# A change to a kernel

A Trainium2 kernel in raw Bass. Each change is traced through the code before it is run; then its result is given, and at the end why.

## The inputs

From the reference program:

~~~python
D_MODEL = 1024
BATCH = 1
SEQ = 1024
DEPTH = 1
DEC_BATCH = 8
DEC_SEQ = 4
PAST_LEN = 4096
PAGE_SIZE = 128
LRU_WIDTH = 768
LRU_BLOCKS = 12
LRU_BLOCK = LRU_WIDTH // LRU_BLOCKS
CONV_W = 4
RG_C = 8.0
SSM_WIDTH = 512
SSM_GROUP = 16
SSM_GROUPS = SSM_WIDTH // SSM_GROUP
SSM_STATE = 64
ATTN_HEADS = 12
HEAD_DIM = 64
ATTN_WIDTH = ATTN_HEADS * HEAD_DIM
DILATED_GROUPS = ((128, 1), (512, 4), (2048, 16))
W_MAX = max(w for w, _ in DILATED_GROUPS)
Q_BLOCK = 128
N_BRANCH = 3
D_FF = 4 * D_MODEL
IN_COLS = LRU_WIDTH + SSM_WIDTH + 3 * ATTN_WIDTH + N_BRANCH * D_MODEL
SPLITS = (LRU_WIDTH, LRU_WIDTH + SSM_WIDTH, LRU_WIDTH + SSM_WIDTH + ATTN_WIDTH,
          LRU_WIDTH + SSM_WIDTH + 2 * ATTN_WIDTH, LRU_WIDTH + SSM_WIDTH + 3 * ATTN_WIDTH)
RMS_EPS = 1e-6
NEG_INF = -1e30
kernel_name = 'hybrid_rglru_s5_dilated_attn_decode_step'
~~~

The reference program's inputs, by name, type and shape:

~~~text
x_prompt: float32 [1, 1024, 1024]
x_sample: float32 [8, 4, 1024]
state_conv: float32 [1, 8, 3, 768]
state_lru: float32 [1, 8, 768]
state_ssm_re: float32 [1, 8, 32, 64]
state_ssm_im: float32 [1, 8, 32, 64]
cache_k: float32 [1, 8, 2048, 12, 64]
cache_v: float32 [1, 8, 2048, 12, 64]
norm_pre_mix: float32 [1, 1024]
norm_post_mix: float32 [1, 1024]
norm_pre_mlp: float32 [1, 1024]
norm_post_mlp: float32 [1, 1024]
w_in: float32 [1, 1024, 6656]
conv_w: float32 [1, 4, 768]
conv_b: float32 [1, 768]
lru_wr: float32 [1, 12, 64, 64]
lru_br: float32 [1, 12, 64]
lru_wi: float32 [1, 12, 64, 64]
lru_bi: float32 [1, 12, 64]
lru_lambda: float32 [1, 768]
ssm_lambda_re: float32 [1, 32, 64]
ssm_lambda_im: float32 [1, 32, 64]
ssm_log_dt: float32 [1, 32]
ssm_b_re: float32 [1, 32, 64, 16]
ssm_b_im: float32 [1, 32, 64, 16]
ssm_c_re: float32 [1, 32, 16, 64]
ssm_c_im: float32 [1, 32, 16, 64]
ssm_d: float32 [1, 32, 16]
glu_w: float32 [1, 512, 1024]
glu_b: float32 [1, 1024]
w_proj_a: float32 [1, 768, 1024]
w_proj_b: float32 [1, 512, 1024]
w_proj_c: float32 [1, 768, 1024]
w_out: float32 [1, 1024, 1024]
mlp_w1: float32 [1, 1024, 4096]
mlp_w2: float32 [1, 4096, 1024]
~~~

## The kernel

This version passes the check below. Parts that the changes do not touch are left out, as marked.

~~~python
from contextlib import ExitStack
import numpy as np
import concourse.bass as bass
from concourse import mybir
F32 = mybir.dt.float32
F32R = mybir.dt.float32r
ALU = mybir.AluOpType
ACT = mybir.ActivationFunctionType
P = 128
D = 1024
KD = D // P
T = 1024
NB, TS = 8, 4
NS = NB * TS
N = T + NS
NBLK, BLK = 3, (T + NS) // 3
LRU, S5W, AW, DFF = 768, 512, 768, 4096
HEADS, HD = 12, 64
HP = HEADS // 2
CW = 4
G, GC, NST = 32, 16, 64
J = G // 2
L = 8
C = T // L
EPS = 1e-6
W_MAX = 2048
GROUPS = ((128, 1), (512, 4), (2048, 16))
NEAR = 512
# ... lines 29 to 35 left out
T_U, T_XA, T_Q, T_K, T_V = S5W // P, LRU // P, HP, HP, HP
T_GATE = 3 * KD
T_IN = T_U + T_XA + T_Q + T_K + T_V + T_GATE
K_B = S5W // P
# ... lines 40 to 45 left out
P_GLU = T_IN // 2
# ... lines 47 to 53 left out
UPS = list(range(2, NCH))
SUPER = [1, 2, 3, 0]
T_NAMES = ["11", "t1", "t2", "22", "t3", "21", "t4"]
# ... lines 57 to 59 left out
E_DOWN = NP * len(UPS)
# ... lines 61 to 69 left out
OWN_HIGH = KD + 4
UP_HIGH = [1, 2, 4, 5]
AFTER = [[], [], [0], [1, 2], [3], [4, 5], [6], [7]]
R_XA, R_Q, R_K, R_V = 0, T_XA, T_XA + T_Q, T_XA + T_Q + T_K
T_KEEP = T_XA + T_Q + T_K + T_V
S5_JS = [(0, 3), (3, 3), (6, 3), (9, 3), (12, 2), (14, 2)]
S5_N = len(S5_JS)
# ... lines 77 to 83 stand in the diff
S5_STEPS += [None, ("out", S5_N - 1), None, ("s5_end", 0), ("first_loads", 0)]
LRU_TICK, LRU_STEP = 25 * NT + 1, 12
LRU_STEPS = {0: ["conv0"], 1: ["conv1"], 2: ["lru_load"], 3: ["gate_r"], 5: ["gate_s"], 6: ["decay0"], 7: ["decay1"],
             8: ["decay2", "root"], 9: ["gate_i"], 10: ["scan0"], 11: ["scan1", "scan2", "lru_store"]}
QUADS, ROUNDS = NB // 4, HP * NB // 4
S_TICK, S_STEP = 28 * NT, 6
S_STEPS = {0: ["scores"], 1: ["exp", "k_load"], 2: ["p_turn"], 4: ["values"], 5: ["o_turn", "v_load"]}
SIDE = {SIDE0 * NT + _n: [_step] for _n, _step in enumerate(S5_STEPS) if _step}
SIDE[23 * NT] = [("qk_load", 0)]
SIDE[25 * NT] = [("queries", 0)]
SIDE[28 * NT + 1] = [("vn_load", 0)]
SIDE[29 * NT] = [("v_turn", 0)]
for _r in range(ROUNDS):
    for _n, _names in S_STEPS.items():
        SIDE.setdefault(S_TICK + S_STEP * _r + _n, []).extend((_x, _r) for _x in _names)
for _t in range(T_XA):
    for _n, _names in LRU_STEPS.items():
        SIDE.setdefault(LRU_TICK + LRU_STEP * _t + _n, []).extend((_x, _t) for _x in _names)
SIDE.setdefault(S_TICK + S_STEP * (ROUNDS - 2) + 3, []).append(("pair_load", 0))
SIDE.setdefault(S_TICK + S_STEP * (ROUNDS - 1) + 3, []).append(("bias_load", 0))
# ... lines 104 to 140 left out
def wait(eng, sem, value):
    if isinstance(value, int) and value <= 0:
        return
    eng.wait_ge(sem, value)
# ... lines 145 to 154 left out
        per = self.n - n0
# ... lines 156 to 172 left out
def hybrid_layer(nc, t):
    v, s, pe = nc.vector, nc.scalar, nc.tensor
    with ExitStack() as ctx:
        def sem(name):
            return ctx.enter_context(nc.semaphore(name))
        def sems(name, n):
            return [sem(f"{name}{i}") for i in range(n)]
        def own(name, shape, dt=F32):
            return ctx.enter_context(nc.sbuf_tensor(name, shape, dt))
        w_raw = own("w_raw", [P, 2, KD * P])
        w_hi = own("w_hi", [P, 2, KD, P], F32R)
        w_lo = own("w_lo", [P, 2, KD, P], F32R)
        zeros = own("zeros", [P, KD * P // 2])
        stage = own("stage", [P, 2, N])
        ident = own("ident", [P, P])
        ones = own("ones", [P, P])
        gains = own("gains", [P, 4, KD])
        glu_b = own("glu_b", [P, 2, K_B])
        lam = own("lam", [P, T_XA])
        lru_k = own("lru_k", [P, T_XA])
        sp = own("sp", [P, 5, T_XA])
        ROW = 4 * N
        AREA = 2 * KD * ROW
# ... lines 196 to 199 left out
        def at(area, off, name, shape, dt=F32):
            start, size = areas[area]
            assert off + 4 * int(np.prod(shape[1:])) <= size, name
            return nc.alloc_sbuf_tensor_at(name, shape, dt, offset=start + off)
        op_hi = at("A", 0, "op_hi", [P, KD, N], F32R)
        op_lo = at("A", AREA // 2, "op_lo", [P, KD, N], F32R)
        hid_hi = at("B", 0, "hid_hi", [P, 2 * FCH, N], F32R)
        hid_lo = at("B", AREA // 2, "hid_lo", [P, 2 * FCH, N], F32R)
        acc = at("R", 0, "acc", [P, KD, N])
        resid = at("A", 0, "resid", [P, KD, N])
        mop_hi, mop_lo = hid_hi, hid_lo
        def weight_slot(off, name):
# ... lines 212 to 218 stand in the diff
        mix_sum = at("A", AREA // 2 + 2 * ROW + 4 * (KD + 2) * BLK, "mix_sum", [P, BLK])
        pre_rs = at("A", AREA // 2 + 2 * ROW + 4 * (KD + 3) * BLK, "pre_rs", [P, BLK])
        mix_rs, mix_rstd, mix_tmp = (stage[:, 0, n * BLK:(n + 1) * BLK] for n in range(3))
        pre_sq, pre_sum = [stage[:, 1, n * BLK:(n + 1) * BLK] for n in range(2)], stage[:, 1, 2 * BLK:]
        relu_t = at("A", 4 * ROW, "relu_t", [P, 2, N])
        def piece(q):
            return slice(q * BLK, (q + 1) * BLK)
# ... lines 226 to 271 left out
        h_d = nc.dram_tensor("tmp_h", (NP * len(SUPER), P, FCH * HALF), F32, kind="Internal").ap()
        hp_d = nc.dram_tensor("tmp_hp", (2, P, N), F32, kind="Internal").ap()
# ... lines 274 to 305 left out
            return 3 * q + 1 if q else 2
        def even_summed(q):
            return 3 * q + 5
        class NormTiles:
            def __init__(self, area, name):
                self.sq = at(area, AREA // 2, name + "_sq", [P, 2, N])
                self.sum = at(area, AREA // 2 + 2 * ROW, name + "_sum", [P, N])
# ... lines 313 to 318 stand in the diff
        glu_src = [stage[:, 0], stage[:, 1], prod_t[:, 0], prod_t[:, 1]]
        rx = at("BR", 0, "rx", [P, 2, J, L + 1, GC])
        ph = at("BR", 18432, "ph", [P, 2, J, C])
        wt = at("BR", 34816, "wt", [P, 2, J, L, GC])
        wtt = at("BR", 34816, "wtt", [P, 2, J, P])
        toep = at("BR", 51200, "toep", [P, 2, 6, P])
        uch = at("BR", 57344, "uch", [P, 2, 6, C + 2 * NB])
        kpad = at("BR", 64256, "kpad", [GC, 6, 7 * GC + P])
# ... lines 327 to 336 left out
        s5_in = at("BR", 92608, "s5_in", [P, 3, J])
# ... lines 338 to 342 left out
        s5_t = own("s5_t", [P, 24, J])
# ... lines 344 to 360 left out
        bias = at("BR", 14336, "bias", [P, T])
# ... lines 362 to 370 left out
        pts = at("BR", 53888, "pts", [P, KT + 1, P])
        so = at("BR", 57984, "so", [P, P])
        sq32 = at("BR", 58496, "sq32", [P, HP, NB, 32])
        qkvs = at("BR", 64640, "qkvs", [P, 3, HP, NS])
        vnew = at("BR", 66944, "vnew", [NS, HP, P])
        sbias = at("BR", 70016, "sbias", [P, NK])
# ... lines 377 to 383 stand in the diff
            return ap.rearrange("p (b n) -> p b n", b=4)
        o_11 = [stage[:, 0], pre_rstd[:]]
        rstd_ps, own_ps = (ps[:, n, 0:LAST_B] for n in (7, 4))
        total_ps = [ps[:, n, 0:LAST_B] for n in (5, 6)]
        def blocks(ap):
            return ap.rearrange("p (b n) -> p b n", b=NBLK)
        def pset(b):
            return ps[:, 3 * b:3 * b + 3, 0:BLK]
        w_loaded = sems("w_loaded", 2)
        w_split = sems("w_split", 2)
        w_zero, w_half = sem("w_zero"), sem("w_half")
        mm_ready = sems("mm_ready", 2)
        mm_free = sems("mm_free", 2)
        act_own, dve_own = sem("act_own"), sem("dve_own")
        stored = sems("stored", 2)
        const_in, s5_par_in = sem("const_in"), sem("s5_par_in")
        x_in = sems("x_in", KD)
        class NormSems:
            def __init__(self, name, tiles):
                self.t = tiles
                self.sq = sem(name + "_sq")
                self.added = sem(name + "_added")
                self.sum = sem(name + "_sum")
                self.rs = sem(name + "_rs")
                self.h = sem(name + "_h")
                if name in ("n_in", "n_pre"):
                    self.hi = sem(name + "_hi")
                    self.lo = sem(name + "_lo")
        n_in = NormSems("n_in", t_in)
        n_mix, n_pre, n_ff = (NormSems(x, t_late) for x in ("n_mix", "n_pre", "n_ff"))
        a5, d5, d5p = sem("a5"), sem("d5"), sem("d5p")
        s5_turned, s5_wtt, s5_taps, s5_kpad, s5_v, s5_v_read, s5_us, s5_st, s5_out, s5_y = (
            sem("s5_" + x) for x in ("turned", "wtt", "taps", "kpad", "v", "v_read", "us", "st", "out", "y"))
# ... lines 417 to 422 left out
        lru_xc, lru_mm, lru_sig, lru_u, lru_sq, lru_h = (
            sem("lru_" + x) for x in ("xc", "mm", "sig", "u", "sq", "h"))
        lam_e, lam_a = sem("lam_e"), sem("lam_a")
# ... lines 426 to 430 left out
        qk_in, vn_in, tab_in = sem("qk_in"), sem("vn_in"), sem("tab_in")
# ... lines 432 to 486 left out
        u_rows, u_new = scratch_rows(t["u_d"])
        y_rows, y_new = scratch_rows(t["y5_d"])
        def by_group(x):
            return x.rearrange("(t c) g n -> c t g n", c=GC)
        def u_stored(n):
            return 16 * (U_DMAS * min(n, T_U // 2) + max(n - T_U // 2, 0))
        block = ctx.enter_context(nc.Block())
        @block.sync
        def _(sy):
            def weights(i):
                for b in range(2):
                    wait(sy, w_split[b], i)
                    src = t["w"].rearrange("(i b) p k -> i b p k", b=2)
                    src = src[i, b] if isinstance(i, int) else src[bass.ds(i, 1), b].rearrange("a p k -> p (a k)")
                    sy.dma_start(w_raw[:, b], src).then_inc(w_loaded[b], 16)
# ... lines 502 to 520 stand in the diff
            sy.wait_ge(us_zero, 1)
            sy.dma_start(s0[:], t["s0"]).then_inc(s0_in, 16)
            for b in range(2):
                sy.wait_ge(stored[b], u_stored(T_U // 2))
            new = u_new.rearrange("(g c) n -> c g n", c=GC)
            for a in range(2):
                for tau in range(TS):
                    row = (a * TS + tau) * GC
                    sy.dma_start(us[row:row + GC, a], new[:, :, tau * NB:(tau + 1) * NB]).then_inc(us_in, 16)
            def u_load(c):
                j0, nj = S5_JS[c]
                wait(sy, s5_out, c - 1)
                sy.dma_start(uch[:, c % 2, 0:2 * nj, NB:NB + C], u_rows[:, 2 * j0:2 * (j0 + nj)]).then_inc(ug_in[c % 2], 16)
            def toep_load(c):
# ... lines 535 to 537 left out
                for tau in range(L):
                    off = (L - 1 - tau) * GC
                    sy.dma_start(toep[tau * GC:(tau + 1) * GC, c % 2, 0:2 * nj], kpad[:, 0:2 * nj, off:off + P]).then_inc(toep_in[c % 2], 16)
            def y_store(c):
# ... lines 542 to 545 left out
                for tau in range(TS):
                    sy.dma_start(y_new.rearrange("(g c) n -> c g n", c=GC)[:, g, tau * NB:(tau + 1) * NB],
                                 yg[tau * GC:(tau + 1) * GC, 0:2 * nj, 0:NB]).then_inc(yd_out, 16)
            def lru_load(m):
# ... lines 550 to 552 left out
                for dst, src in ((lru_x[:, CW - 1:], t["keep"][R_XA + m, :, 0:T]),
# ... lines 554 to 557 left out
                    sy.dma_start(dst, src).then_inc(lru_in[m % 2], 16)
# ... lines 559 to 575 left out
            def sp_step(name, n):
# ... lines 577 to 582 left out
                elif name == "s5_end":
# ... lines 584 to 587 left out
                    sy.wait_ge(yd_out, 16 * S5_N * (1 + TS))
                    sy.wait_ge(s5_out, S5_N)
                elif name == "first_loads":
# ... lines 591 to 593 left out
                    for g in range(4):
                        sy.dma_start(sbias[32 * g:32 * g + 2 * TS, 0:NCK], t["sbias"][0:2 * TS]).then_inc(tab_in, 16)
                        sy.dma_start(nbias[32 * g:32 * g + 2 * TS], t["nbias"][0:2 * TS, g:NB:4]).then_inc(tab_in, 16)
                    for u in range(4):
                        v_unit(u)
                elif name == "qk_load":
                    for b in range(2):
                        sy.wait_ge(stored[b], u_stored((T_U + R_V) // 2))
# ... lines 602 to 606 left out
                elif name == "vn_load":
                    for b in range(2):
                        sy.wait_ge(stored[b], u_stored((T_U + T_KEEP) // 2))
# ... lines 610 to 624 left out
                elif name == "bias_load":
                    sy.wait_ge(sa_s, ROUNDS)
                    sy.dma_start(bias[:], t["bias"]).then_inc(bias_in, 16)
# ... lines 628 to 638 left out
            for b in range(2):
                sy.wait_ge(stored[b], u_stored(T_IN // 2))
# ... lines 641 to 746 left out
            def t_store(g, name):
# ... lines 748 to 752 left out
                src = o_11[g % 2] if name == "11" else o_t[name]
# ... lines 754 to 757 left out
            sy.wait_ge(w_split[0], P_MLP + 4)
            up_quad(0, "11")
            plain_store(5)
            sy.wait_ge(w_split[1], P_MLP + 4)
# ... lines 762 to 806 left out
            def job_load(c):
# ... lines 808 to 812 left out
                for name in ("22", "12", "11", "21"):
                    src = hp_d[c] if name == "12" else h_d[T_NAMES.index(name)][:, c * N:(c + 1) * N]
                    sy.dma_start(j_t[name], src).then_inc(j_in.sem, 16)
# ... lines 816 to 819 left out
            for n in range(len(SUPER)):
                for i in range(NP):
# ... lines 822 to 838 left out
                    if n + 1 < len(SUPER):
                        w0, l0 = 4 * len(UPS) + 8 * n, E_DOWN + 2 * NP * n
# ... lines 841 to 866 left out
                        sy.wait_ge(y_done, rows_added(q, k + 1))
                    sy.dma_start(t["y"][:, k, last_piece(q)], res_rows[k][:, last_piece(q)]).then_inc(y_out, 16)
            sy.wait_ge(y_out, 16 * KD * LAST_P)
        @block.gpsimd
        def _(pool):
            pool.memset(zeros[:], 0.0).then_inc(w_zero, 1)
# ... lines 873 to 880 stand in the diff
                hi, lo = (w.rearrange("p k m -> p (k m)") for w in (to or (w_hi[:, b], w_lo[:, b])))
                pool.tensor_tensor(hi.rearrange("p (a m) -> p a m", a=2), w_raw[:, b].rearrange("p (a m) -> p a m", a=2), zeros[:].unsqueeze(1).broadcast_to([P, 2, KD * P // 2]), ALU.add).then_inc(w_half, 1)
                pool.wait_ge(w_half, 2 * i + (b + 1 - skip))
                pool.tensor_tensor(lo, w_raw[:, b], hi.bitcast(F32), ALU.subtract).then_inc(w_split[b], 1)
            def pair(i, before, uses, skip=0):
                for b in range(2):
                    split(i, b, (mm_ready[b], uses + 1) if before == SINGLE else (mm_ready[1], uses + (1 + b)), skip)
            def run(first, last):
                kind, u0 = PAIRS[first - 1], USES[first - 1]
                assert all(k == kind for k in PAIRS[first - 1:last - 1])
                if last - first == 1:
                    pair(first, kind, u0)
# ... lines 893 to 901 stand in the diff
            for g in range(NG):
                r = g % 3
                pool.wait_ge(at_den, g + 1)
                for a in range(2):
                    for m, w, q, first in members(g):
                        x = sm[:, 2 * r + a, P * first:P * (first + q + 1)]
                        pool.tensor_scalar(x, x, mx[:, r, 2, m, a:a + 1], 1.0, ALU.mult, ALU.mult).then_inc(at_pn, 1)
            run(P_GLU + 1, P_A + 1)
            run(P_A + 1, P_OUT)
            for n in range(KD):
                pool.wait_ge(o_half, n + 1)
                pool.tensor_tensor(out_w[n][1][:].rearrange("p k m -> p (k m)"), w_raw[:, n % 2],
                                   out_w[n][0][:].rearrange("p k m -> p (k m)").bitcast(F32), ALU.subtract).then_inc(w_split[n % 2], 1)
            for n in range(4):
                hi, lo = first_w[n]
                pool.wait_ge(o_half, KD + n + 1)
                pool.tensor_tensor(lo[:].rearrange("p k m -> p (k m)"), w_raw[:, n % 2],
                                   hi[:].rearrange("p k m -> p (k m)").bitcast(F32), ALU.subtract).then_inc(w_split[n % 2], 1)
# ... lines 920 to 922 left out
            def low(e, src):
                hi, lo = (w.rearrange("p k m -> p (k m)") for w in slot(e))
                past(pool, w_high, e + 1)
                pool.tensor_tensor(lo, src, hi.bitcast(F32), ALU.subtract).then_inc(w_low.sem, 1)
# ... lines 927 to 985 left out
                for k in range(KD):
                    if not own_row(q, k):
                        n = rows_added(q, k)
                        pool.wait_ge(last_rows, n + 1)
                        y = res_rows[k][:, last_piece(q)]
                        pool.tensor_tensor(y, y, ff_tmp[n % 4], ALU.add).then_inc(y_done, 1)
# ... lines 992 to 1032 stand in the diff
                        whole = min(BLK, T - n * BLK)
                        s.activation(
                            stage[:, b, 0:T].rearrange("p (t k) -> p k t", t=L)[:, n * BLK // L:(n * BLK + whole) // L],
                            ps[:, 3 * b + n, 0:whole].rearrange("p (k t) -> p k t", t=L), ACT.Copy)
# ... lines 1037 to 1048 stand in the diff
                one = pair[i, b] if isinstance(i, int) else pair[bass.ds(i, 1), b].rearrange("a p k -> p (a k)")
                stage_free(i + first, b, i * 16 + u_stored(first))
                s.activation(blocks(stage[:, b]), pset(b), func).then_inc(mm_free[b], 1)
                weight_high(i + first + 1, b)
                store(i + first, b, one)
            with act.Fori(0, (SIDE0 - T_U) // 2) as i:
                for b in range(2):
                    tile_out(i, b, t["keep"], ACT.Copy)
            def s5_acts(name, c):
                j0, nj = S5_JS[c]
                n = nj * P
                if name == "turn":
                    act.wait_ge(s5_turned, c + 1)
                    s.activation(wtt[:, :, j0:j0 + nj].rearrange("p a j m -> p a (j m)"), ps[:, 6:8, 0:n], ACT.Copy).then_inc(s5_wtt, 1)
                if name == "taps":
                    act.wait_ge(s5_taps, c + 1)
                    wait(act, toep_in[(c - 1) % 2], 16 * L * ((c + 1) // 2))
                    s.activation(kpad[:, 0:2 * nj].rearrange("c (j a) x -> c a j x", a=2)[:, :, :, 7 * GC:],
                                 ps[0:GC, 6:8, 0:n].rearrange("c a (j x) -> c a j x", x=P), ACT.Copy).then_inc(s5_kpad, 1)
                if name == "out":
                    act.wait_ge(s5_out, c + 1)
                    wait(act, yd_out, 16 * (1 + TS) * c)
# ... lines 1071 to 1073 left out
            def lru_acts(name, m):
                par = lru_ld[m % 2]["par"]
                if name == "gate_r":
                    act.wait_ge(lru_mm, 3 * m + 1)
                    wait(act, lru_h, m)
                    s.activation(lru_a[:, 0:T], ps[:, 6:8, :].rearrange("p b n -> p (b n)"), ACT.Sigmoid,
                                 bias=par[:, 5:6]).then_inc(lru_sig, 1)
                elif name == "gate_s":
                    act.wait_ge(lru_mm, 3 * m + 2)
                    s.activation(lru_a[:, T:N], ps[:, 6, 0:NS], ACT.Sigmoid, bias=par[:, 5:6]).then_inc(lru_sig, 1)
                    s.activation(lru_i[:, T:N], ps[:, 6, NS:2 * NS], ACT.Sigmoid, bias=par[:, 6:7]).then_inc(lru_sig, 1)
                    act.wait_ge(lru_sig, 5 * m + 3)
                    s.activation(lru_a[:], lru_a[:], ACT.Tanh, scale=lru_k[:, m:m + 1]).then_inc(lru_sig, 1)
                elif name == "gate_i":
                    act.wait_ge(lru_mm, 3 * m + 3)
                    s.activation(lru_i[:, 0:T], ps[:, 6:8, :].rearrange("p b n -> p (b n)"), ACT.Sigmoid,
                                 bias=par[:, 6:7]).then_inc(lru_sig, 1)
                elif name == "root":
                    act.wait_ge(lru_u, m + 1)
                    s.activation(lru_b[:], lru_b[:], ACT.Sqrt).then_inc(lru_sq, 1)
            def sample_acts(name, r):
                if name == "v_turn":
                    act.wait_ge(sa_vt, 1)
                    s.activation(vnew[:].rearrange("p (a h) m -> p a (h m)", a=2), ps[0:NS, 6:8, 0:3 * P], ACT.Copy).then_inc(sa_vn, 1)
                elif name == "exp":
                    act.wait_ge(sa_nb, r + 1)
                    s.activation(sms[:], sms[:], ACT.Exp, bias=mxs[:, 1:2], scale=SCALE, accum_out=mxs[:, 2:3]).then_inc(sa_p, 1)
                elif name == "p_turn":
                    act.wait_ge(sa_t, r + 1)
                    s.activation(pts[:].rearrange("p j m -> p (j m)"), ps[:, 6:8, :].rearrange("p b n -> p (b n)"),
                                 ACT.Copy).then_inc(sa_pt, 1)
# ... lines 1105 to 1127 left out
            def at_copy(g, k):
                act.wait_ge(at_t, P_GRAN[g][k] + 1)
                wait(act, at_pv, g - 1)
                s.activation(pt[:, g % 2, 4 * k:4 * k + 4].rearrange("p j m -> p (j m)"), ps[:, 4, :], ACT.Copy).then_inc(at_even, 1)
            def at_values(w):
# ... lines 1133 to 1135 left out
                s.activation(vn[:, w % 2, 0:4].rearrange("p j m -> p (j m)"), ps[:, 4, :], ACT.Copy).then_inc(at_even, 1)
            def at_outputs(g):
                act.wait_ge(at_pv, g + 1)
                for m, w, q, first in members(g):
                    wait(act, yo_out[w % 2], 16 * (w // 2))
                    s.activation(yo[:, w % 2, P * q:P * q + P], ps[:, 6 + g % 2, P * m:P * m + P], ACT.Copy).then_inc(at_o, 1)
# ... lines 1142 to 1153 left out
            for k in range(K_B):
# ... lines 1155 to 1157 left out
                s.activation(op_hi[:, k, T:N].rearrange("p (b t) -> p t b", t=TS),
                             glu_src[k][:, T:N].rearrange("p (t b) -> p t b", t=TS), ACT.Copy).then_inc(op_h, 1)
            act.wait_ge(op_l, K_B)
            for n in range(K_B):
                act.wait_ge(mm_ready[0], USES[P_GLU] + n + 1)
                wait(act, glu_y, n)
                s.activation(blocks(prod_t[:, 0]), pset(0), ACT.Sigmoid, bias=glu_b[:, 1, n:n + 1]).then_inc(mm_free[0], 1)
                act.wait_ge(glu_y, n + 1)
                s.activation(op_hi[:, K_B + n], prod_t[:, 1], ACT.Copy).then_inc(glu_h, 1)
            def operand(dst, first, k):
                act.wait_ge(op_in[k % 2], 16 * ((first - K_B) // 2 + k // 2 + 1))
                s.activation(dst[:, k], stage[:, k % 2], ACT.Copy).then_inc(op_h, 1)
# ... lines 1170 to 1257 left out
            def entry_high(e):
# ... lines 1259 to 1262 left out
                if e < E_DOWN:
                    g, name = e // NP, UP_ORDER[e % NP][0]
                    src = up_source(g, name)
# ... lines 1266 to 1269 left out
                else:
                    n, i, u = (e - E_DOWN) // (2 * NP), (e - E_DOWN) // 2 % NP, e % 2
                    name = DOWN_ORDER[i][0]
                    src = down_source(n, u, name)
# ... lines 1274 to 1278 left out
                s.activation(slot(e)[0].rearrange("p k m -> p (k m)"), src, ACT.Copy).then_inc(w_high.sem, 1)
            def t_high_part(j):
                past(act, t_raw_in[j % 2], 16 * (j // 2 + 1))
                past(act, entry, E_DOWN + 2 * (j - 1) if j >= 2 else E_DOWN - NP + 2 + j)
                s.activation(down_op[j % 2][0][:].rearrange("p k n -> p (k n)"), t_raw[j % 2][:].rearrange("p k n -> p (k n)"),
                             ACT.Copy).then_inc(t_high.sem, 1)
            def keep(g, name, x):
# ... lines 1286 to 1290 left out
                s.activation(four(o_11[g % 2] if name == "11" else o_t[name]), banks(x), ACT.Copy).then_inc(kept_act.sem, 1)
            def square(g, name):
# ... lines 1293 to 1298 left out
                s.activation(x, x, ACT.Square).then_inc(squared.sem, 1)
# ... lines 1300 to 1304 left out
            for k in range(KD):
                act.wait_ge(x2_out[k], 16 * NBLK)
            act.wait_ge(n_pre.lo, KD * NBLK)
# ... lines 1308 to 1315 left out
            act.wait_ge(mm_ready[1], USES[P_MLP] + 2)
# ... lines 1317 to 1319 left out
            act.wait_ge(mm_ready[0], USES[P_MLP] + 4)
# ... lines 1321 to 1324 left out
            act.wait_ge(mm_ready[1], USES[P_MLP] + 4)
# ... lines 1326 to 1329 left out
            for e in range(E_ALL):
# ... lines 1331 to 1335 left out
                if e >= E_DOWN:
                    j, u = (e - E_DOWN) // 2, e % 2
                    if j < NP or j == 3 * NP:
# ... lines 1339 to 1347 left out
                        s.activation(in_pieces(sums[j % NP], u), down_banks(u), ACT.Copy).then_inc(kept_act.sem, 1)
# ... lines 1349 to 1360 left out
            def odd_square(q):
                past(act, kept_dve, LAST_KEPT)
                if q:
                    act.wait_ge(n_ff.added, odd_summed(q - 1))
                s.activation(odd_sq, odd_rows(q), ACT.Square).then_inc(n_ff.sq, 1)
            def even_square(q, first, last):
                act.wait_ge(last_kept, sums_done(q, last - 1))
                s.activation(even_sq[first // 2][:, first % 2:first % 2 + last - first], even_rows(q, first, last),
                             ACT.Square).then_inc(n_ff.sq, 1)
            def last_root(q):
                act.wait_ge(n_ff.sum, q + 1)
                wait(act, n_ff.h, q)
                s.activation(ff_rs, total_ps[q % 2], ACT.Sqrt, bias=EPS, scale=1.0 / D).then_inc(n_ff.rs, 1)
# ... lines 1374 to 1389 left out
        def _(dve):
# ... lines 1391 to 1393 left out
            def ts(out, a, x, op, y=None, op2=None):
                step(v.tensor_scalar(out, a, x, y, op, op2) if op2 else v.tensor_scalar(out, a, x, None, op))
            def add_square(n, k):
                dve.wait_ge(n.sq, k + 1)
                wait(dve, n.added, k)
                if k == 0:
# ... lines 1400 to 1431 stand in the diff
            ts(sp[:, 2], sp[:, 1], 2.0, ALU.add)
            step(v.reciprocal(sp[:, 2], sp[:, 2]))
            tt(sp[:, 1], sp[:, 1], sp[:, 2], ALU.mult)
            tt(sp[:, 2], sp[:, 1], sp[:, 1], ALU.mult)
            ts(sp[:, 3], sp[:, 2], 1.0 / 17, ALU.mult)
            for n in range(15, 1, -2):
                step(v.scalar_tensor_tensor(out=sp[:, 3], in0=sp[:, 3], scalar=1.0 / n, in1=sp[:, 2], op0=ALU.add, op1=ALU.mult))
            step(v.scalar_tensor_tensor(out=sp[:, 3], in0=sp[:, 3], scalar=1.0, in1=sp[:, 1], op0=ALU.add, op1=ALU.mult))
# ... lines 1440 to 1468 left out
            dve.wait_ge(s5_par_in, 48)
            dve.wait_ge(a5, 1)
# ... lines 1471 to 1480 left out
            v.tensor_scalar(tiny(3), tiny(7), 3.1415925, -3.1415925, ALU.min, ALU.max).then_inc(d5p, 1)
            dve.wait_ge(a5, 4)
            dve.wait_ge(d5p, 1)
# ... lines 1484 to 1549 left out
            sq = half_t[:, 0, 0:2 * J * NB].rearrange("p (a j b) -> p a j b", a=2, j=J)
            cmul([sf[:, 0], sf[:, 1]], [wide(pw[:, k, :, TS], NB) for k in range(2)], [s0[:, 0], s0[:, 1]],
                 sq[:, 0], sq[:, 1])
            dve.wait_ge(us_in, 16 * 2 * TS)
# ... lines 1554 to 1632 left out
            def sample_work(name, r):
                if name == "queries":
                    dve.wait_ge(qk_in, 32)
                    for a in range(2):
                        rows = slice(HD * a, HD * a + HD)
# ... lines 1638 to 1659 left out
                elif name == "o_turn":
                    dve.wait_ge(sa_ot, r + 1)
                    for a in range(2):
                        rows = slice(HD * a, HD * a + HD)
# ... lines 1664 to 1717 left out
            for k in range(K_B):
                dve.wait_ge(op_h, k + 1)
                hi, lo = op_hi[:, k].bitcast(F32), op_lo[:, k]
# ... lines 1721 to 1883 left out
            def x_low_part(name, src):
                past(dve, x_high, X_OPS.index(name) + 1)
                hi, lo = up_op[name]
# ... lines 1887 to 1910 left out
            def t_low_part(j):
                past(dve, t_high, j + 1)
                hi, lo = down_op[j % 2]
# ... lines 1914 to 1923 left out
            def low(e):
                n, i, u = (e - E_DOWN) // (2 * NP), (e - E_DOWN) // 2 % NP, e % 2
                hi, lo = (w.rearrange("p k m -> p (k m)") for w in slot(e))
# ... lines 1927 to 2012 left out
            def odd_sum(q):
                dve.wait_ge(n_ff.sq, odd_squared(q))
                v.tensor_tensor(odd_sq[:, 0:2], odd_sq[:, 0:2], odd_sq[:, 2:4], ALU.add).then_inc(n_ff.added, 1)
                dve.wait_ge(n_ff.added, odd_summed(q) - 1)
                v.tensor_tensor(pre_rstd[:, last_piece(q)], odd_sq[:, 0], odd_sq[:, 1], ALU.add).then_inc(n_ff.added, 1)
            def even_sum(q):
                dve.wait_ge(n_ff.sq, even_squared(q, 3))
                v.tensor_tensor(even_sq[0], even_sq[0], even_sq[1], ALU.add).then_inc(n_ff.added, 1)
            def last_inverse(q):
                dve.wait_ge(n_ff.rs, q + 1)
                wait(dve, last_rows, KD * q)
                v.reciprocal(rstd_ps, ff_rs).then_inc(n_ff.h, 1)
                dve.wait_ge(n_ff.h, q + 1)
            def last_row(q, k):
                n = rows_added(q, k)
                src = last_acc(q, k)
# ... lines 2029 to 2063 left out
        def _(te):
            def product(i, b, kts, dst, w0, hi, lo, ready, uses, tick=None):
                wait(te, w_split[b], i + 1)
                wait(te, mm_free[dst], uses)
                for n, k in enumerate(kts):
                    ready(k)
                    for part, (w, x) in enumerate(((w_hi, hi), (w_hi, lo), (w_lo, hi))):
                        for q in range(NBLK):
                            mm = pe.matmul(ps[:, 3 * dst + q, 0:BLK], w[:, b, w0 + n], x[:, k, q * BLK:(q + 1) * BLK],
                                           start=(n == 0 and part == 0), stop=(n == len(kts) - 1 and part == 2))
                    if n == len(kts) - 1:
                        mm.then_inc(mm_ready[dst], 1)
                    if tick:
# ... lines 2077 to 2105 stand in the diff
            def s5_turn(c):
                j0, nj = S5_JS[c]
                te.wait_ge(d5, 1)
                for a in range(2):
                    for j in range(nj):
                        mm = pe.transpose(ps[:, 6 + a, P * j:P * j + P],
                                          wt[:, a, j0 + j].rearrange("p t c -> p (t c)"), ident[:])
# ... lines 2113 to 2138 left out
            def s5_outputs(c):
                j0, nj = S5_JS[c]
                te.wait_ge(toep_in[c % 2], 16 * L * (c // 2 + 1))
# ... lines 2142 to 2227 left out
            for b in range(2):
                te.wait_ge(mm_free[b], T_IN // 2)
# ... lines 2230 to 2312 left out
            def out_tile(q, pos):
# ... lines 2314 to 2320 left out
                hi, lo = out_w[n]
# ... lines 2322 to 2371 left out
            for b in range(2):
                te.wait_ge(w_split[b], P_MLP + 2)
                te.wait_ge(mm_free[b], USES[P_MLP] + 1)
                hi, lo = up_w[b]
# ... lines 2376 to 2426 left out
            def strassen(e, op, bank):
                w_h, w_l = slot(e)
# ... lines 2429 to 2483 left out
def kernel(**inputs):
# ... lines 2485 to 2504 left out
    blocks = np.zeros((T_XA, P, 2, P), np.float32)
# ... lines 2506 to 2518 left out
    rows = np.concatenate([np.arange(W_MAX - NEAR, W_MAX),
# ... lines 2520 to 2529 left out
    arrays = dict(
        w=stream.reshape(-1, P, KD * P),
        x=np.concatenate([_features(a["x_prompt"]), _features(a["x_sample"])], axis=2),
        ident=np.eye(P, dtype=np.float32), ones=np.ones((P, P), np.float32),
        gains=np.stack([a[k].reshape(KD, P).T for k in ("norm_pre_mix", "norm_post_mix", "norm_pre_mlp", "norm_post_mlp")], 1),
        glu_b=a["glu_b"].reshape(2, K_B, P).transpose(2, 0, 1),
        lam=a["lru_lambda"].reshape(T_XA, P).T,
# ... lines 2537 to 2545 left out
        bias=_log_count(T - P + np.arange(P)[:, None] - np.arange(T)[None, :]),
# ... lines 2547 to 2570 left out
    old_new, new = slice(0, T), slice(T, N)
# ... lines 2572 to 2581 left out
~~~

## The check

Each version is built for the chip and then run in the instruction-level simulator with its race detector on. The run must end, and the outputs must be finite and agree with the reference within bounds. A version can fail by a data race, a semaphore race, a deadlock, NaN or inf, wrong values, a read of memory that it has not written, or a refusal by the build. The simulator fills memory that was never written with NaN and refuses most reads of bytes that still belong to an earlier tile.

## Change 1, to the kernel above

~~~diff
--- before.py
+++ after.py
@@ -77,7 +77,7 @@
 S5_COLS = C + NB
 TICKS = (2, 5, 7)
 NT = len(TICKS)
-SIDE0 = 12
+SIDE0 = 16
 S5_STEPS = [("turn", 0), ("taps", 0), ("states", 0)]
 for _c in range(1, S5_N):
     S5_STEPS += [("turn", _c), ("taps", _c), ("states", _c), ("out", _c - 1)]
@@ -212,7 +212,10 @@
             return (at("A", off, name + "_hi", [P, KD, P], F32R), at("A", off + KD * P * 4, name + "_lo", [P, KD, P], F32R))
         out_w = [weight_slot(6 * ROW, "ow0"), weight_slot(AREA // 2 + 6 * ROW, "ow1"), (w_hi[:, 0], w_lo[:, 0]), (w_hi[:, 1], w_lo[:, 1]),
                  weight_slot(0, "ow4"), weight_slot(8192, "ow5"), weight_slot(16384, "ow6"), weight_slot(AREA // 2, "ow7")]
+        ps = ctx.enter_context(nc.psum_tensor("ps", [P, 8, 512], F32))
         up_w = out_w[0:2]
+        early_w = [(at("B", 2 * n * KD * P * 4, f"early{n}_hi", [P, KD, P], F32R),
+                    at("B", (2 * n + 1) * KD * P * 4, f"early{n}_lo", [P, KD, P], F32R)) for n in range(2)]
         first_w = [out_w[2], out_w[3]] + up_w
         res_p = at("A", AREA // 2 + 2 * ROW, "res_p", [P, KD, BLK])
         mix_sq = at("A", AREA // 2 + 2 * ROW + 4 * KD * BLK, "mix_sq", [P, 2, BLK])
@@ -313,6 +316,10 @@
                 self.rs = at(area, AREA // 2 + 3 * ROW, name + "_rs", [P, N])
                 self.rstd = at(area, AREA // 2 + 4 * ROW, name + "_rstd", [P, N])
                 self.tmp = at(area, AREA // 2 + 5 * ROW, name + "_tmp", [P, 2, N])
+        def w_of(i, b):
+            return early_w[b] if i == 1 else (w_hi[:, b], w_lo[:, b])
+        IN_PIECES = [slice(0, 512), slice(512, 1024), slice(1024, N)]
+        in_ps = [ps_in[:, 0:x.stop - x.start] for ps_in, x in zip((ps[:, 6], ps[:, 7], ps[:, 6]), IN_PIECES)]
         t_in, t_late = NormTiles("B", "n0"), NormTiles("A", "n1")
         gate_t = at("B", 6 * ROW, "gate_t", [P, 2, N])
         prod_t = at("B", AREA // 2 + 6 * ROW, "prod_t", [P, 2, N])
@@ -377,7 +384,6 @@
         nbias = at("BR", 73728, "nbias", [P, QUADS, NS])
         mxs = at("BR", 73984, "mxs", [P, 4])
         yos = at("BR", 83968, "yos", [P, HP, NB, TS])
-        ps = ctx.enter_context(nc.psum_tensor("ps", [P, 8, 512], F32))
         def banks(x):
             return ps[:, 4 * x:4 * x + 4, 0:QUART]
         def four(ap):
@@ -502,19 +508,28 @@
             def weight_pairs(first, last):
                 with sy.Fori(first, last) as i:
                     weights(i)
+            def u_store(i):
+                for b in range(2):
+                    sy.wait_ge(n_in.added, KD + 2 * i + b + 1)
+                    for g in range(P // GC):
+                        sy.dma_start(by_group(u_rows)[:, :, P // GC * (2 * i + b) + g],
+                                     stage[g * GC:(g + 1) * GC, b, 0:T].rearrange("p (t n) -> p t n", t=L)).then_inc(stored[b], 16)
+                    sy.dma_start(u_new[(2 * i + b) * P:(2 * i + b + 1) * P], stage[:, b, T:N]).then_inc(stored[b], 16)
             for k in range(KD):
+                if k == 2:
+                    weights(0)
                 sy.dma_start(acc[:, k], t["x"][:, k]).then_inc(x_in[k], 16)
-            sy.dma_start(ident[:], t["ident"]).then_inc(const_in, 16)
-            sy.dma_start(ones[:], t["ones"]).then_inc(const_in, 16)
-            sy.dma_start(gains[:], t["gains"]).then_inc(const_in, 16)
-            sy.dma_start(glu_b[:], t["glu_b"]).then_inc(const_in, 16)
-            sy.dma_start(lam[:], t["lam"]).then_inc(const_in, 16)
-            weights(0)
+            weights(1)
+            weights(2)
+            u_store(0)
+            sy.wait_ge(n_in.lo, KD)
             sy.wait_ge(n_in.h, KD)
             sy.dma_start(s5_in[:], t["s5_par"]).then_inc(s5_par_in, 16)
             sy.dma_start(bc_in[:], t["s5_bc"]).then_inc(s5_par_in, 16)
             sy.dma_start(s5_d[:], t["s5_d"]).then_inc(s5_par_in, 16)
-            weight_pairs(1, 5)
+            weights(3)
+            u_store(1)
+            weights(4)
             def weight_tile(n):
                 wait(sy, w_split[n % 2], n // 2)
                 sy.dma_start(w_raw[:, n % 2], t["w"][n]).then_inc(w_loaded[n % 2], 16)
@@ -873,8 +888,8 @@
             pool.wait_ge(w_zero, 1)
             def low_of(i, b):
                 pool.wait_ge(w_half, 2 * i + b + 1)
-                pool.tensor_tensor(w_lo[:, b].rearrange("p k m -> p (k m)"), w_raw[:, b],
-                                   w_hi[:, b].rearrange("p k m -> p (k m)").bitcast(F32), ALU.subtract).then_inc(w_split[b], 1)
+                hi, lo = (w[:].rearrange("p k m -> p (k m)") for w in (w_of(i, b) if isinstance(i, int) else w_of(0, b)))
+                pool.tensor_tensor(lo, w_raw[:, b], hi.bitcast(F32), ALU.subtract).then_inc(w_split[b], 1)
             def split(i, b, used, skip=0, to=None):
                 pool.wait_ge(*used)
                 pool.wait_ge(w_loaded[b], 16 * (i + 1))
@@ -893,9 +908,13 @@
                 else:
                     with pool.Fori(first, last) as i:
                         pair(i, kind, (i - first) * kind + u0)
+            for i in range(2):
+                for b in range(2):
+                    low_of(i, b)
             for b in range(2):
-                low_of(0, b)
-            with pool.Fori(1, P_GLU + 1) as i:
+                pool.wait_ge(mm_ready[b], 1)
+                low_of(2, b)
+            with pool.Fori(3, P_GLU + 1) as i:
                 for b in range(2):
                     pool.wait_ge(mm_ready[b], i)
                     low_of(i, b)
@@ -992,41 +1011,34 @@
         @block.scalar
         def _(act):
             step = Steps(act, act_own)
-            def squares(n, src, ready):
-                for k in range(KD):
-                    ready(k)
-                    wait(act, n.added, k - 1)
-                    s.activation(n.t.sq[:, k % 2], src[:, k], ACT.Square).then_inc(n.sq, 1)
-            def root(n):
-                act.wait_ge(n.sum, 1)
-                s.activation(blocks(n.t.rs[:]), pset(0), ACT.Sqrt, bias=EPS, scale=1.0 / D).then_inc(n.rs, 1)
-            def high_parts(n):
-                for k in range(KD):
-                    act.wait_ge(n.h, k + 1)
-                    s.activation(op_hi[:, k], n.t.tmp[:, k % 2], ACT.Copy).then_inc(n.hi, 1)
             def weight_high(i, b):
                 act.wait_ge(w_loaded[b], 16 * (i + 1))
-                s.activation(w_hi[:, b].rearrange("p k m -> p (k m)"), w_raw[:, b], ACT.Copy).then_inc(w_half, 1)
-            squares(n_in, acc, lambda k: act.wait_ge(x_in[k], 16))
+                hi = (w_of(i, b) if isinstance(i, int) else w_of(0, b))[0]
+                s.activation(hi[:].rearrange("p k m -> p (k m)"), w_raw[:, b], ACT.Copy).then_inc(w_half, 1)
+            for dst, name in ((gains, "gains"), (ones, "ones"), (ident, "ident"), (glu_b, "glu_b"), (lam, "lam")):
+                act.dma_start(dst[:], t[name]).then_inc(const_in, 16)
+            for k in range(KD):
+                act.wait_ge(x_in[k], 16)
+                wait(act, n_in.added, k - 1)
+                s.activation(t_in.sq[:, k % 2], acc[:, k], ACT.Square).then_inc(n_in.sq, 1)
+                if k == 0:
+                    act.wait_ge(const_in, 80)
+                s.activation(op_hi[:, k], acc[:, k], ACT.Copy, scale=gains[:, 0, k:k + 1]).then_inc(n_in.hi, 1)
+                if k == 1:
+                    for b in range(2):
+                        weight_high(0, b)
             for b in range(2):
-                weight_high(0, b)
-            root(n_in)
-            high_parts(n_in)
-            act.wait_ge(lam_a, 1)
-            s.activation(sp[:, 1], sp[:, 0], ACT.Exp, scale=-1.0).then_inc(lam_e, 1)
-            act.wait_ge(s5_par_in, 48)
-            s.activation(s5_t[:, 0], s5_in[:, 2], ACT.Tanh, scale=1.0 / 16).then_inc(a5, 1)
-            act.wait_ge(d5p, 1)
-            s.activation(s5_t[:, 4], s5_t[:, 2], ACT.Tanh, scale=0.5).then_inc(a5, 1)
-            s.activation(s5_t[:, 5], s5_t[:, 3], ACT.Sin).then_inc(a5, 1)
-            s.activation(s5_t[:, 6], s5_t[:, 3], ACT.Sin, scale=0.5).then_inc(a5, 1)
+                weight_high(1, b)
+            for n, x in enumerate(IN_PIECES):
+                act.wait_ge(n_in.sum, n + 1)
+                s.activation(t_in.rs[:, x], in_ps[n], ACT.Sqrt, bias=EPS, scale=1.0 / D).then_inc(n_in.rs, 1)
             def stage_free(i, b, last):
                 act.wait_ge(mm_ready[b], i + 1)
                 wait(act, stored[b], last)
             def store(i, b, dst):
                 act.wait_ge(mm_free[b], i + 1)
                 act.dma_start(dst, stage[:, b]).then_inc(stored[b], 16)
-            for i in range(T_U // 2):
+            def u_raw(i):
                 for b in range(2):
                     stage_free(i, b, u_stored(i))
                     for n in range(NBLK):
@@ -1037,12 +1049,29 @@
                     s.activation(stage[:, b, T:N].rearrange("p (t b) -> p b t", t=TS),
                                  ps[:, 3 * b + 2, T - 2 * BLK:BLK].rearrange("p (b t) -> p b t", t=TS),
                                  ACT.Copy).then_inc(mm_free[b], 1)
-                    weight_high(i + 1, b)
-                    act.wait_ge(mm_free[b], i + 1)
-                    for g in range(P // GC):
-                        act.dma_start(by_group(u_rows)[:, :, P // GC * (2 * i + b) + g],
-                                      stage[g * GC:(g + 1) * GC, b, 0:T].rearrange("p (t n) -> p t n", t=L)).then_inc(stored[b], 16)
-                    act.dma_start(u_new[(2 * i + b) * P:(2 * i + b + 1) * P], stage[:, b, T:N]).then_inc(stored[b], 16)
+            def normed_high(k):
+                act.wait_ge(n_in.h, k + 1)
+                if k < KD - 1:
+                    act.wait_ge(n_in.sum, len(IN_PIECES) + k + 1)
+                else:
+                    act.wait_ge(mm_ready[1], 2)
+                s.activation(op_hi[:, k], t_in.tmp[:, k % 2], ACT.Copy).then_inc(n_in.hi, 1)
+            u_raw(0)
+            for b in range(2):
+                weight_high(2, b)
+            for k in range(KD - 2):
+                normed_high(k)
+            u_raw(1)
+            for k in range(KD - 2, KD):
+                normed_high(k)
+            act.wait_ge(lam_a, 1)
+            s.activation(sp[:, 1], sp[:, 0], ACT.Exp, scale=-1.0).then_inc(lam_e, 1)
+            act.wait_ge(s5_par_in, 48)
+            s.activation(s5_t[:, 0], s5_in[:, 2], ACT.Tanh, scale=1.0 / 16).then_inc(a5, 1)
+            act.wait_ge(d5p, 1)
+            s.activation(s5_t[:, 4], s5_t[:, 2], ACT.Tanh, scale=0.5).then_inc(a5, 1)
+            s.activation(s5_t[:, 5], s5_t[:, 3], ACT.Sin).then_inc(a5, 1)
+            s.activation(s5_t[:, 6], s5_t[:, 3], ACT.Sin, scale=0.5).then_inc(a5, 1)
             def tile_out(i, b, dst, func):
                 pair = dst.rearrange("(i b) p k -> i b p k", b=2)
                 first = T_U // 2 if func == ACT.Copy else (T_U + T_KEEP) // 2
@@ -1400,32 +1429,39 @@
                     v.tensor_copy(n.t.sum[:], n.t.sq[:, 0]).then_inc(n.added, 1)
                 else:
                     v.tensor_tensor(n.t.sum[:], n.t.sum[:], n.t.sq[:, k % 2], ALU.add).then_inc(n.added, 1)
-            def add_squares(n):
-                for k in range(KD):
-                    add_square(n, k)
-            def inverse_root(n):
-                dve.wait_ge(n.rs, 1)
-                step(v.reciprocal(n.t.rstd[:], n.t.rs[:]))
-            def normed_parts(n, src, gain):
-                for k in range(KD + 1):
-                    if k < KD:
-                        wait(dve, n.lo, k - 1)
-                        v.scalar_tensor_tensor(out=n.t.tmp[:, k % 2], in0=src[:, k], scalar=gains[:, gain, k:k + 1],
-                                               in1=n.t.rstd[:], op0=ALU.mult, op1=ALU.mult).then_inc(n.h, 1)
-                    if k:
-                        dve.wait_ge(n.hi, k)
-                        v.tensor_tensor(op_lo[:, k - 1], n.t.tmp[:, (k - 1) % 2], op_hi[:, k - 1].bitcast(F32),
-                                        ALU.subtract).then_inc(n.lo, 1)
             def add_normed(n, gain, done):
                 for k in range(KD):
                     step(v.scalar_tensor_tensor(out=n.t.tmp[:, 0], in0=acc[:, k], scalar=gains[:, gain, k:k + 1],
                                                 in1=n.t.rstd[:], op0=ALU.mult, op1=ALU.mult))
                     v.tensor_tensor(resid[:, k], resid[:, k], n.t.tmp[:, 0], ALU.add).then_inc(done, 1)
                     dve.wait_ge(done, k + 1)
-            add_squares(n_in)
             dve.wait_ge(const_in, 80)
-            inverse_root(n_in)
-            normed_parts(n_in, acc, 0)
+            for k in range(KD):
+                add_square(n_in, k)
+                dve.wait_ge(n_in.hi, k + 1)
+                v.scalar_tensor_tensor(out=op_lo[:, k], in0=acc[:, k], scalar=gains[:, 0, k:k + 1], in1=op_hi[:, k].bitcast(F32),
+                                       op0=ALU.mult, op1=ALU.subtract).then_inc(n_in.lo, 1)
+            for n, x in enumerate(IN_PIECES):
+                dve.wait_ge(n_in.rs, n + 1)
+                step(v.reciprocal(t_in.rstd[:, x], t_in.rs[:, x]))
+            def scale_u(i):
+                for b in range(2):
+                    dve.wait_ge(mm_free[b], i + 1)
+                    rows = stage[:, b, 0:T].rearrange("p (t k) -> p t k", t=L)
+                    v.tensor_tensor(rows, rows, t_in.rstd[:, 0:T].rearrange("p (k t) -> p t k", t=L), ALU.mult)
+                    new = stage[:, b, T:N].rearrange("p (t b) -> p t b", t=TS)
+                    v.tensor_tensor(new, new, t_in.rstd[:, T:N].rearrange("p (b t) -> p t b", t=TS), ALU.mult).then_inc(n_in.added, 1)
+            scale_u(0)
+            for k in range(KD + 1):
+                if k < KD:
+                    wait(dve, n_in.lo, KD + k - 1 if k > 1 else 0)
+                    v.scalar_tensor_tensor(out=t_in.tmp[:, k % 2], in0=acc[:, k], scalar=gains[:, 0, k:k + 1],
+                                           in1=t_in.rstd[:], op0=ALU.mult, op1=ALU.mult).then_inc(n_in.h, 1)
+                if k:
+                    dve.wait_ge(n_in.hi, KD + k)
+                    v.tensor_tensor(op_lo[:, k - 1], t_in.tmp[:, (k - 1) % 2], op_hi[:, k - 1].bitcast(F32),
+                                    ALU.subtract).then_inc(n_in.lo, 1)
+            scale_u(1)
             v.scalar_tensor_tensor(out=sp[:, 0], in0=lam[:], scalar=-1.0, in1=lam[:], op0=ALU.mult,
                                    op1=ALU.max).then_inc(lam_a, 1)
             dve.wait_ge(lam_e, 1)
@@ -2077,29 +2113,39 @@
                         tick(k)
             def nothing(k):
                 pass
-            def product_pair(tiles, kts, hi, lo, ready, uses):
-                for i, b, dst, w0 in tiles:
-                    wait(te, w_split[b], i + 1)
-                    wait(te, mm_free[dst], uses)
-                for n, k in enumerate(kts):
+            def product_pair(i, ready, done):
+                for b in range(2):
+                    te.wait_ge(w_split[b], i + 1)
+                    wait(te, mm_free[b], i)
+                for k in range(KD):
                     ready(k)
-                    for i, b, dst, w0 in tiles:
-                        for part, (w, x) in enumerate(((w_hi, hi), (w_hi, lo), (w_lo, hi))):
+                    for b in range(2):
+                        w_h, w_l = w_of(i, b)
+                        for part, (w, x) in enumerate(((w_h, op_hi), (w_h, op_lo), (w_l, op_hi))):
                             for q in range(NBLK):
-                                mm = pe.matmul(ps[:, 3 * dst + q, 0:BLK], w[:, b, w0 + n], x[:, k, q * BLK:(q + 1) * BLK],
-                                               start=(n == 0 and part == 0), stop=(n == len(kts) - 1 and part == 2))
-                        if n == len(kts) - 1:
-                            mm.then_inc(mm_ready[dst], 1)
-            def sum_squares(n, uses):
-                te.wait_ge(n.added, KD)
-                wait(te, mm_free[0], uses)
-                for q in range(NBLK):
-                    mm = pe.matmul(ps[:, q, 0:BLK], ones[:], n.t.sum[:, q * BLK:(q + 1) * BLK], start=True, stop=True)
-                mm.then_inc(n.sum, 1)
+                                mm = pe.matmul(ps[:, 3 * b + q, 0:BLK], w[:, k], x[:, k, q * BLK:(q + 1) * BLK],
+                                               start=(k == 0 and part == 0), stop=(k == KD - 1 and part == 2))
+                        if k == KD - 1:
+                            mm.then_inc(mm_ready[b], 1)
+                    if done and k < KD - 1:
+                        mm.then_inc(n_in.sum, 1)
+            def in_total(n):
+                x = IN_PIECES[n]
+                pe.matmul(in_ps[n], ones[:], t_in.sum[:, x], start=True, stop=True).then_inc(n_in.sum, 1)
+            def first_ready(k):
+                te.wait_ge(n_in.lo, k + 1)
+                if k == KD - 1:
+                    te.wait_ge(n_in.added, KD)
+                    for n in range(2):
+                        in_total(n)
             te.wait_ge(const_in, 80)
-            sum_squares(n_in, 0)
-            product_pair([(0, b, b, 0) for b in range(2)], range(KD), op_hi, op_lo, lambda k: te.wait_ge(n_in.lo, k + 1), 0)
-            with te.Fori(1, SIDE0 // 2) as i:
+            product_pair(0, first_ready, False)
+            te.wait_ge(n_in.rs, 1)
+            in_total(2)
+            product_pair(1, nothing, True)
+            product(2, 0, range(KD), 0, 0, op_hi, op_lo, lambda k: te.wait_ge(n_in.lo, KD + k + 1), 2)
+            product(2, 1, range(KD), 1, 0, op_hi, op_lo, nothing, 2)
+            with te.Fori(3, SIDE0 // 2) as i:
                 for b in range(2):
                     product(i, b, range(KD), b, 0, op_hi, op_lo, nothing, i)
             halves = [slice(NST * a, NST * a + NST) for a in range(2)]
~~~

### Trace

1. Hunks in diff order.
- Constants: `SIDE0` goes from 12 to 16, which shifts every key of the form `SIDE0 * NT + _n` in `SIDE` and the trip counts that use `SIDE0`.
- Buffers: `ps` is allocated earlier. `early_w` takes area B from offset 0, four pieces of KD*P*4 = 4096 B.
- `w_of`, `IN_PIECES` and `in_ps` are added. They use banks 6, 7 and 6 for the sum of squares.
- SP: weights 0 to 4 are issued explicitly. `u_store` moves here from Activation, waits on `n_in.added` and increments `stored`. The constants leave this queue.
- Pool: `low_of` runs for pairs 0, 1 and 2, then a loop from 3.
- Activation: issues the constants, takes squares, makes unnormalised `op_hi`, roots in three pieces, then `u_raw` and `normed_high`.
- Vector: unnormalised `op_lo`, `scale_u` on `stage`, then the normalised parts.
- PE: new `product_pair`, `in_total`, and a loop from 3 to `SIDE0 // 2`.

2. The schedule table, by hand. `TICKS = (2, 5, 7)`, so NT = 3. `S5_STEPS` starts with three entries, indices 0 to 2. Each c from 1 to 5 adds four: c=1 fills 3-6, c=2 fills 7-10, c=3 fills 11-14, c=4 fills 15-18, c=5 fills 19-22. So 19 is ("turn", 5), 20 ("taps", 5), 21 ("states", 5), 22 ("out", 4). Then 23 None, 24 ("out", 5), 25 None, 26 ("s5_end", 0), 27 ("first_loads", 0).

3. Keys before: 36 + n, so 36 to 63. Keys after: 48 + n, so 48 to 75. Do the fixed keys meet them? `SIDE[23 * NT] = [("qk_load", 0)]` is key 69, and `SIDE[25 * NT] = [("queries", 0)]` is key 75. Both are plain assignments made after the comprehension, not `setdefault(...).extend`.
   - 69 - 48 = 21, so ("states", 5) is replaced.
   - 75 - 48 = 27, so ("first_loads", 0) is replaced.
   Before, 69 and 75 lay past 63 and replaced nothing. Later keys (`LRU_TICK` = 76, `S_TICK` = 84) do not touch 48 to 75, and no printed line puts the two steps back. Lines 104 to 140 are left out.

4. What goes with `first_loads`? In `sp_step` that branch holds the `sbias` and `nbias` loads, each `.then_inc(tab_in, 16)`, eight DMAs in all, and `v_unit(u)` for u in 0..3. The name is dispatched only from the table as far as the print shows. `sbias` and `nbias` then lose these loads, and `tab_in` gets none of the 128 it used to get. The sample scores (key 84 on) need those tables. Their wait on `tab_in` stands in left-out lines, yet a semaphore of that name likely exists for such a wait. A wait for it can never be met. Value units 0 to 3 are likewise never loaded by this branch, so a wait for their arrival would stall too.

5. What goes with ("states", 5)? `S5_JS[5]` = (14, 2): groups 28 to 31 lose their state step. Output step 5 at key 72 is still run. `act.wait_ge(s5_out, c + 1)` with c=5 needs `s5_out` = 6, and SP's `s5_end` at key 74 has `sy.wait_ge(s5_out, S5_N)` and `sy.wait_ge(yd_out, 16 * S5_N * (1 + TS))` = 480. If the outputs of PE wait on the chunk's states through `s5_st`, the count stops one short and PE stalls at key 72, before the scores. The lines of `s5_outputs` past the `toep_in` wait are not printed, so this is the likely first stall but not a proven one.

6. Does anything in the new front fail earlier? Weights: `weights(0)` is issued before x tile 2, and Activation waits for it after k=1, whose x tiles 0 and 1 are already queued. `weights(1)` waits `w_split[b]` ≥ 1, given by `low_of(0, b)`. `weights(2)` waits 2, given by `low_of(1, b)`. `w_half` runs 1, 2, 3, 4, matching `2 * i + b + 1`. No cycle.

7. Squares and parts. Vector at k waits sq k+1 and hi k+1. Activation at k waits added k-1. First, middle and last trips advance. `op_hi` uses `gains`, covered by `const_in` 80, which is five DMAs of 16. PE's first `ones` use follows its own wait for 80.

8. Banks 6 and 7. `in_total(0)` and `in_total(1)` write 6 and 7 after `added` 8. PE waits `n_in.rs` ≥ 1 before `in_total(2)` rewrites bank 6. So Activation's read of bank 6 is complete, and bank 7 is read while PE writes 6. No conflict. The main products use 0 to 5.

9. Overwrite of `op_hi[k]` while PE reads it for pair 1? `sum` is 3 after the totals, and pair 1 adds one per k < 7. `normed_high(k)` waits 4 + k; at k=0 that is 4, at k=6 it is 10, and k=7 waits `mm_ready[1]` ≥ 2. The Trainium skill's tensor engine page states that MATMULs complete in program order, so the last matmul's increment covers the reads for that k. `op_lo[k]` is written after `hi` ≥ KD + k + 1, so it is ordered too.

10. Around `u_raw(1)`: it waits `mm_ready` 2 and `stored` 144 for one pair's nine DMAs, which come from `u_store(0)` after `added` 9 and 10. Vector reaches those in `scale_u(0)` once `mm_free` is 1. At k=6 Vector needs lo 13, already there, then hi 14, made by `normed_high(5)` before `u_raw(1)`. At k=7 it waits hi 15, after `u_raw(1)`, which does not wait on it. SP's `weights(3)` waits `w_split` 3 from `low_of(2, b)`, needing `weight_high(2, b)` after `u_raw(0)`. No cycle.

11. Weight slots: pair 2 rewrites `w_hi` after `mm_ready[b]` ≥ 1 through `stage_free`, and `w_lo` after Pool's `mm_ready` wait. Pair 1 sits in B 0 to 16384, below `gate_t` at 25344 and n0's tiles at AREA // 2. `tile_out` runs (16 - 4) // 2 = 6 trips, covering pairs 2 to 7, and PE's loop 3 to 7 matches.

12. Weighing. The front section is ordered as far as printed. The table loses two steps on every schedule. Missing increments leave later waits unmet: probably PE or SP in the last S5 chunk, otherwise the wait for `tab_in` in the sample attention. Unwritten reads or wrong values would come first only if those left-out waits did not exist. The forecast is a hang.

Verdict before the run: it deadlocks (chance of passing: 3 in 100).

### Result

The version failed with a data race.

~~~text
RaceCondition: Single-core race (core 0)
WRITE(qkvs_201) without proper synchronization with prior op READ(kpad_158) that updates toep_in1 to 272, but this WRITE only waited on toep_in1 >= 256. Both are SDMA packets (numbered per (queue, engine) ring, over the whole run, in the order their producers registered them): prior is packets on HWDGE queue of SP (qSPDynamicHW) engines 0,1,2,3,4,5,6,7,8,9,10,11,12,13,14,15 (#148 on engine 0); current is packets on HWDGE queue of SP (qSPDynamicHW) engines 0,1,2,3,4,5,6,7,8,9,10,11,12,13,14,15 (#157 on engine 0): the two DMAs spray these bytes over their engines differently (or the simulator do [cut]
Prior Instruction I-413 :  SP DMACopy wait:S[s5_out]>=4 out=[dt.float32@toep_156_set+768:[[1536, 16], [128, 4], [1, 128]]] in=[dt.float32@kpad_158_set+112:[[1440, 16], [240, 4], [1, 128]]] queue=qSPDynamicHW mode=Copy oob_is_err=True cce_op=AluOpType.bypass single_packet=False ant_dge_precooked=False  update:S[toep_in1]+=16
Current Instruction I-425 :  SP DMACopy wait:S[stored1]>=432 out=[dt.float32@qkvs_201_set:[[576, 128], [32, 6], [1, 32]]] in=[dt.float32@out_keep_set+812032:[[1056, 128], [135168, 6], [1, 32]]] queue=qSPDynamicHW mode=Copy oob_is_err=True cce_op=AluOpType.bypass single_packet=False ant_dge_precooked=True  update:S[qk_in]+=16
~~~

## Trying a fix

The prior read is I-413, the `tau` = 0 DMA of `toep_load(5)`: offset 112 is `(L - 1) * GC`, four groups are `2 * nj`, and 272 is 256 plus 16. The current write is `qk_load`: its 432 is `u_stored(11)`. `qkvs` (BR 64640 to 66944) lies inside `kpad` (64256 to 70016), and only `toep_in1` >= 256 was known. The message is cut after the engine lists. `SIDE0 = 16` puts `s5_end` at key 74, while `qk_load` stays at 69, replacing `("states", 5)`; `queries` at 75 replaces `("first_loads", 0)`. Both plain assignments must move past 75, before the scores at 84. Extending the old lists would restore the lost steps but still load `qkvs` before `s5_end`. Keys 76 and 81 keep `SIDE0 = 16` and the original order.

~~~diff
--- before.py
+++ after.py
@@ -90,6 +90,6 @@
 S_STEPS = {0: ["scores"], 1: ["exp", "k_load"], 2: ["p_turn"], 4: ["values"], 5: ["o_turn", "v_load"]}
 SIDE = {SIDE0 * NT + _n: [_step] for _n, _step in enumerate(S5_STEPS) if _step}
-SIDE[23 * NT] = [("qk_load", 0)]
-SIDE[25 * NT] = [("queries", 0)]
+SIDE[25 * NT + 1] = [("qk_load", 0)]
+SIDE[27 * NT] = [("queries", 0)]
 SIDE[28 * NT + 1] = [("vn_load", 0)]
 SIDE[29 * NT] = [("v_turn", 0)]
~~~

Keys 48 to 75 keep every S5 step. SP now passes the `s5_out` and `yd_out` waits of `s5_end`, then `first_loads`, before it writes `qkvs`; `queries` still waits for `qk_in`. The LRU entries at 76 and 81 are added by `setdefault(...).extend`, so nothing is replaced. The main risk is left-out code that relied on the former gap between S5 and the LRU steps, or a later fault hidden by this race. A pass is more likely than not. Chance of passing: 72 in 100.

The patched version passed the check.

The pass confirms the two moved entries together, not each alone; the patched version was not run on a chip. It cures the fault and keeps `SIDE0 = 16`. "must move past 75" is too strong: appending both to key 75 in order would also follow `s5_end`. "the original order" holds against S5 and the scores; `queries`, once before the LRU keys, now follows those at 76 to 79.

## Why change 1 failed

The deciding rule is reuse of bytes only after their readers finish. Before the change `s5_end`, at key 62, gave that order through its `s5_out` and `yd_out` waits: `s5_outputs` first waits on `toep_in` for all of a chunk's Toeplitz loads, which are the reads of `kpad`. The lines that raise `s5_out` are left out. The Trainium skill's DMA page adds that nothing orders DMAs across the 16 engines. If the two DMAs spray these bytes over their engines differently, a chip could put query data into the Toeplitz tables. Not run.

The trace in hindsight. Step 3 reached the right place, key 69, but asked only which entry the assignment replaced. It did not ask which steps now stood on the wrong side of it. Steps 2 and 3 gave `s5_end` its key, 74, and no step set that against `qk_load` at 69.

No step compared the offsets and shapes of `kpad` and `qkvs` in area BR. Those, with the two waits in `s5_end` and the two keys, point to the race before any run, though the lines of `qk_load` that write `qkvs` are left out.

Step 5 treated `s5_end` only as something that might stall, and missed that it guards the reuse of BR. Step 12 left a data race out of its ranking and put a hang first.

The lost ("states", 5) and ("first_loads", 0) are a real second fault by the printed table. Whether they would end in a hang was not run, since the race stopped the version. The patched version keeps both: its S5 keys run from 48 to 75, and the moved assignments lie past them.

To carry over. When a change shifts some entries of a hand-made step table and leaves others at fixed keys, check for replaced keys, and also check that each step which reuses overlapping bytes is still ordered after their old uses, by the step whose waits retire them or by another wait.
